# A change to a kernel

A Trainium2 kernel in raw Bass for eight cores. Each change is traced through the code before it is run; then its result is given, and at the end why.

## The inputs

From the reference program:

~~~python
D_MODEL = 1024
BATCH = 8
SEQ = 8192
DEPTH = 1
DEC_BATCH = 16
DEC_SEQ = 4096
PAST_LEN = 128
GRID_W = 64
N_MEM = 256
F_GROUPS = 4
F_GROUP_DIM = 96
F_WIDTH = F_GROUPS * F_GROUP_DIM
NA_HEADS = 6
NA_HEAD_DIM = 64
NA_WIDTH = NA_HEADS * NA_HEAD_DIM
CA_HEADS = 4
CA_HEAD_DIM = 64
CA_WIDTH = CA_HEADS * CA_HEAD_DIM
NA_KH_MAX = 8
NA_KW = 16
NA_QBLK = 16
NA_KBLK = 32
N_BRANCH = 3
IN_SPLITS = (F_WIDTH, F_WIDTH, 3 * NA_WIDTH, NA_WIDTH, CA_WIDTH, CA_WIDTH, N_BRANCH * D_MODEL)
IN_WIDTH = F_WIDTH * 2 + NA_WIDTH * 4 + CA_WIDTH * 2 + N_BRANCH * D_MODEL
EPS = 1e-6
NEG = -1e30
kernel_name = "hybrid_fnet_natten_memory_encoder"
def setup_inputs(seed: int = 0) -> dict:
    key = jax.random.key(seed)
    ks = jax.random.split(key, 16)
    f32 = jnp.float32
    nrm = lambda k, shape, s: jax.random.normal(k, shape, f32) * s
    return {
        "x_prompt": nrm(ks[0], (BATCH, SEQ, D_MODEL), 1.0),
        "x_sample": nrm(ks[1], (DEC_BATCH, DEC_SEQ, D_MODEL), 1.0),
        "mem_prompt": nrm(ks[2], (BATCH, N_MEM, D_MODEL), 1.0),
        "mem_sample": nrm(ks[3], (DEC_BATCH, N_MEM, D_MODEL), 1.0),
        "g_norm": 1.0 + nrm(ks[4], (DEPTH, D_MODEL), 0.02),
        "w_in": nrm(ks[5], (DEPTH, D_MODEL, IN_WIDTH), D_MODEL ** -0.5),
        "na_rpb": nrm(ks[6], (DEPTH, NA_HEADS, 2 * NA_KH_MAX - 1, 2 * NA_KW - 1), 0.1),
        "g_mem": 1.0 + nrm(ks[7], (DEPTH, D_MODEL), 0.02),
        "w_mem_kv": nrm(ks[8], (DEPTH, D_MODEL, 2 * CA_WIDTH), D_MODEL ** -0.5),
        "w_f_out": nrm(ks[9], (DEPTH, F_WIDTH, D_MODEL), F_WIDTH ** -0.5),
        "w_na_out": nrm(ks[10], (DEPTH, NA_WIDTH, D_MODEL), NA_WIDTH ** -0.5),
        "w_ca_out": nrm(ks[11], (DEPTH, CA_WIDTH, D_MODEL), CA_WIDTH ** -0.5),
        "w_out": nrm(ks[12], (DEPTH, D_MODEL, D_MODEL), D_MODEL ** -0.5),
        "g_final": 1.0 + nrm(ks[13], (D_MODEL,), 0.02),
    }
~~~

## The kernel

This version passes the check below. Parts that the changes do not touch are left out, as marked.

~~~python
import numpy as np
from contextlib import ExitStack
import concourse.bass as bass
import concourse.mybir as mybir
from concourse.bass_utils import run_bass_kernel_spmd
F32 = mybir.dt.float32
BF16 = mybir.dt.bfloat16
AF = mybir.ActivationFunctionType
ALU = mybir.AluOpType
D = 1024
EPS = 1e-6
NCORES = 8
# ... lines 13 to 18 stand in the diff
    def __len__(self):
        return len(self.a)
    def push(self, x):
# ... lines 22 to 50 left out
class Pool:
    def __init__(self, name, aps, psum=False, fifo=False):
        self.name = name
        self.aps = aps
        self.psum = psum
        self.fifo = fifo
        self.free = [(0.0, i) for i in range(len(aps))]
        self.prev = [[] for _ in aps]
# ... lines 59 to 66 stand in the diff
        self.buf = None
        self.w = []
        self.r = []
        self.users = []
        self.left = 0
        self.fin = 0.0
        self.free_t = 0.0
# ... lines 74 to 79 stand in the diff
    @property
    def a(self):
        return self.ap if self.pool is None else self.pool.aps[self.buf]
class Unit:
    __slots__ = ('eng', 'fns', 'deps', 'cost', 'sem', 'hint', 'tiles', 'writes', 'nbytes', 'users', 'ndep', 'ready', 'fin', 'done', 'dl')
class Trk:
    ENG = ['pe', 'act', 'dve', 'pool', 'sp']
    DMA_RATE = 300e3
    DMA_LAT = 2.2
    def __init__(self, nc, es):
        self.nc = nc
        self.es = es
        self.psem = {e: es.enter_context(nc.semaphore('prog_' + e)) for e in ['pe', 'act', 'dve', 'pool']}
        self.dsem = {}
        self.units = []
        self.hint = 0.0
    def hop(self, a, b):
        if a.sem is not None:
# ... lines 98 to 101 left out
    def op(self, eng, fns, cost, reads=(), writes=(), adds=(), alloc=(), after=(), dma=None, nbytes=0, hint=None):
        u = Unit()
        uid = len(self.units)
        deps = set(after)
        for t in reads:
            deps.update(t.w)
            if t.pool is not None and t.pool.psum:
                deps.update(t.r)
        for t in writes:
            deps.update(t.w)
            deps.update(t.r)
        deps.discard(uid)
        tiles = []
        for t in list(reads) + list(writes) + list(adds) + list(alloc):
            if t not in tiles:
                tiles.append(t)
        for t in reads:
            t.r.append(uid)
        for t in writes:
            t.w = [uid]
            t.r = []
        for t in adds:
            t.w.append(uid)
        for t in tiles:
            t.users.append(uid)
        u.eng = eng
        u.fns = fns if isinstance(fns, list) else [fns]
        u.deps = deps
        u.cost = cost
        u.sem = dma
        u.nbytes = nbytes
        u.hint = self.hint if hint is None else hint
        u.tiles = tiles
        u.writes = list(writes) + list(adds)
        u.users = []
        u.fin = None
        u.done = False
        self.units.append(u)
        return uid
    def dma(self, eng, out, in_, nbytes, sem, reads=(), writes=(), adds=(), after=(), hint=None):
        fn = lambda e, out=out, in_=in_: e.dma_start(out=out(), in_=in_())
# ... lines 143 to 148 stand in the diff
        t.buf = buf
# ... lines 150 to 156 stand in the diff
        E = self.ENG
        for i, u in enumerate(U):
            u.ndep = len(u.deps)
# ... lines 160 to 163 left out
        for i in range(n - 1, -1, -1):
# ... lines 165 to 170 left out
            if u.sem is not None:
# ... lines 172 to 182 left out
        left = n
        busy = {e: 0.0 for e in E}
        while left:
# ... lines 186 to 205 left out
            late = 0.0
            blocked = None
            need = [t for t in u.tiles if t.pool is not None and t.buf is None]
# ... lines 209 to 219 stand in the diff
            if blocked is not None:
                blocked.waiting.append(i)
                continue
# ... lines 223 to 226 left out
                pe_.push((late, d, i))
                continue
            woken = []
# ... lines 230 to 235 stand in the diff
                if p.fifo:
                    p.nextseq += 1
                    woken.append(p)
            if u.sem is not None:
                dma_free = max(dma_free, st) + u.nbytes / self.DMA_RATE
                fin = dma_free + self.DMA_LAT
                free_at[e] = st + (0.7 if e == 'pool' else 0.08)
            else:
                fin = st + u.cost
# ... lines 245 to 278 left out
    def emit(self):
# ... lines 280 to 283 left out
        for u in U:
            if u.sem is not None:
                name, t = u.sem
                u.sem = name if t is None else '%s_%d' % (name, t.buf)
                if u.sem not in self.dsem:
                    self.dsem[u.sem] = self.es.enter_context(nc.semaphore('d_' + u.sem))
# ... lines 290 to 292 left out
        for e in self.ENG:
            for i in order[e]:
                u = U[i]
                if u.sem is not None:
                    dcnt[u.sem] += 16
                    tok[i] = (u.sem, dcnt[u.sem])
# ... lines 299 to 302 left out
        for e in self.ENG:
            L = lists[e]
            wd = {}
            for i in order[e]:
# ... lines 307 to 317 left out
                for k, v in need.items():
# ... lines 319 to 321 left out
                    sem = self.psem[k] if k in self.psem else self.dsem[k]
                    L.append(lambda en, sem=sem, v=v: en.wait_ge(sem, v))
                for fn in u.fns[:-1]:
                    L.append(fn)
                if u.sem is not None:
                    sem = self.dsem[u.sem]
                    L.append(lambda en, fn=u.fns[-1], sem=sem: fn(en).then_inc(sem, 16))
                else:
                    sem = self.psem[e]
                    L.append(lambda en, fn=u.fns[-1], sem=sem: fn(en).then_inc(sem, 1))
            for k, v in list(cnt.items()) + list(dcnt.items()):
                if v > 0 and wd.get(k, 0) < v:
                    wd[k] = v
                    sem = self.psem[k] if k in self.psem else self.dsem[k]
                    L.append(lambda en, sem=sem, v=v: en.wait_ge(sem, v))
# ... lines 337 to 357 left out
def c_act(n):
    return 0.172 + n / 1200.0
def c_dve(n, per=1.0):
    return 0.155 + n / (960.0 * per)
def c_mm(n):
    return max(n, 62) / 2400.0 + 0.0025
KINDS = {
# ... lines 365 to 367 left out
def _consts():
# ... lines 369 to 373 left out
    for kind, L, nb in (('p', 128, 1), ('s', 64, 2)):
        H = L // 2 + 1
        N = 64 * L
# ... lines 377 to 384 left out
        c['f1_' + kind] = f.astype(np.float32)
        cc = np.arange(64)[:, None, None]
        k = np.arange(H)[None, :, None] + L * np.arange(64)[None, None, :]
        th = 2 * np.pi * ((cc * k) % N) / N
# ... lines 389 to 397 stand in the diff
        out.append((i // 49) * 96 + i % 49)
    for i in range(188):
        out.append((i // 47) * 96 + 96 - (1 + i % 47))
    return np.array(out)
def _build_etabs(rpb):
    kc = np.arange(64)[:, None]
    qc = np.arange(64)[None, :]
# ... lines 405 to 419 left out
def build_nc():
    nc = bass.Bass("TRN2", target_bir_lowering=False)
    dt_in = lambda name, shape: nc.dram_tensor(name, list(shape), F32, kind="ExternalInput").ap()
    xp = dt_in("xp", [8192, D])
    xs = dt_in("xs", [2, 4096, D])
    mem = dt_in("mem", [3, 256, D])
    gn = dt_in("gn", [128, 8])
    gmm = dt_in("gmm", [128, 8])
    gfin = dt_in("gfin", [128, D])
    w_in = dt_in("w_in", [D, 5888])
# ... lines 430 to 433 left out
    w_o = dt_in("w_o", [D, D])
    cst = {k: dt_in("c_" + k, v.shape) for k, v in _consts().items()}
# ... lines 436 to 439 left out
    kmd = nc.dram_tensor("kmd", [3, 128, 512], BF16).ap()
    vmd = nc.dram_tensor("vmd", [3, 128, 520], BF16).ap()
    with ExitStack() as es:
# ... lines 443 to 451 stand in the diff
        banks += [es.enter_context(nc.psum_tensor("ps%d" % i, [128, 512], F32))[:] for i in range(4)]
# ... lines 453 to 466 stand in the diff
            o = sm[0]
            sm[0] += (nbytes + 31) // 32 * 32
            return static(name, o, shape, dt)
        ident = small('ident', 256, [128, 128], BF16)
        gn_t = small('gn_t', 32, [128, 8], F32)
        gmm_t = small('gmm_t', 32, [128, 8], F32)
        sgn = small('sgn', 4, [128, 1], F32)
        mh = small('mh', 4, [128, 1], F32)
        SS = Pool('ss', [small('ss%d' % i, 4, [128, 1], F32).ap for i in range(4)])
        RD = Pool('rden', [small('rd%d' % i, 24, [128, 6], F32).ap for i in range(4)])
        o_KM = sm[0]
        f1 = {k: static('f1_' + k, o_KM + 256 * i, [128, 128], BF16) for i, k in enumerate(('p', 's'))}
        o = o_Y
        Wf1 = static('Wf1', o, [128, 8, 384], BF16); o += 6144
        cs96 = static('cs96', o, [96, 98], BF16); o += 224
# ... lines 482 to 487 left out
        def copy_op(eng, out, in_, n, reads, writes=(), adds=(), per=1.0, hint=None, scale=None):
# ... lines 489 to 496 left out
            return 'act' if cp_ctr[0] % 2 else 'dve'
        def load_cast(dst, dst_ap, src, rows, w, eng, scale=None, scale_tile=None, hint=None):
            s = Tile(X1)
# ... lines 500 to 511 stand in the diff
            T.op('pe', [lambda e, k=k: e.transpose(out=bv()[:, k, :], in_=xn.a[:, k * 128:(k + 1) * 128], identity=ident.a) for k in range(8)],
                 8 * c_mm(128), reads=[xn, ident], writes=[b], alloc=[hT])
            dst = (lambda: hT.a) if dst_ap is None else dst_ap
            if eng == 'act':
                T.op('act', lambda e: e.activation(out=dst(), in_=bv(), func=AF.Copy), c_act(1024), reads=[b], adds=[hT])
            else:
                T.op('dve', lambda e: e.tensor_copy(out=dst(), in_=bv()), c_dve(1024, 2.0), reads=[b], adds=[hT])
        def transpose_dma(dst, dst_ap, src, src_ap, nbytes, sem):
            T.op('sp', lambda e: e.dma_start_transpose(out=dst_ap(), in_=src_ap()), 0.0, reads=[src], writes=[dst], dma=(sem, dst), nbytes=2 * nbytes)
# ... lines 521 to 528 stand in the diff
            b = bank()
            wt = Tile(WFT)
            bv = lambda b=b: b.a.bitcast(BF16).rearrange("p (k t) -> p k t", k=8)
            T.op('pe', [lambda e, k=k, g=g, bv=bv: e.transpose(out=bv()[0:96, g, :], in_=Wf1.a[:, k, g * 96:(g + 1) * 96], identity=ident.a) for g in range(4)],
                 4 * c_mm(128), reads=[Wf1, ident], writes=[b], alloc=[wt])
            copy_op(alt(), lambda wt=wt: wt.a, lambda bv=bv: bv()[0:96, 0:4, :], 512, [b], writes=[wt])
            b2 = bank()
            T.op('pe', [lambda e, g=g, wt=wt, b2=b2: e.matmul(b2.a[:, g * 98:(g + 1) * 98], lhsT=wt.a[:, g, :], rhs=cs96.a, start=True, stop=True) for g in range(4)],
                 4 * c_mm(98), reads=[wt, cs96], writes=[b2])
            copy_op(alt(), lambda k=k: Wp.a[:, k, :].rearrange("p (ri g j) -> p g ri j", ri=2, g=4), lambda b2=b2: b2.a[:, 0:392].rearrange("p (g ri j) -> p g ri j", g=4, ri=2), 392, [b2], adds=[Wp])
# ... lines 539 to 552 stand in the diff
            T.hint = hint
# ... lines 554 to 563 stand in the diff
            for hp in range(2):
                b = bank()
                T.op('pe', [lambda e, k=k, hp=hp, b=b: e.matmul(b.a[:, 0:256], lhsT=Wkv.a[:, k, hp * 128:(hp + 1) * 128], rhs=mt.a[:, k, :], start=(k == 0), stop=(k == 7)) for k in range(8)],
                     8 * c_mm(256), reads=[mt, Wkv], writes=[b], alloc=[kt])
# ... lines 568 to 574 left out
            T.dma('sp', lambda: kmd[mi], lambda: kt.a.rearrange("p a b -> p (a b)"), 131072, ('kmd%d' % mi, None), reads=[kt], writes=[kmdt[mi]])
            T.dma('sp', lambda: vmd[mi], lambda: vt.a.rearrange("p a b c -> p (a b c)"), 133120, ('vmd%d' % mi, None), reads=[vt], writes=[vmdt[mi]])
        kmdt = [Tile() for _ in range(3)]
# ... lines 578 to 594 stand in the diff
                if half == 0:
                    pp = Tile(PAIR)
# ... lines 597 to 609 stand in the diff
            L, H = KINDS[kind]['L'], KINDS[kind]['H']
            nb = 128 // L
            S = 64 * L
            col0 = 0 if kind == 'p' else 8192
            Gs = []
            T.hint = base
            for q in range(2):
                G = Tile(G_pool[q])
                Gs.append(G)
                for c0 in range(0, 98, 4):
                    nch = min(4, 98 - c0)
# ... lines 621 to 624 left out
            for q in range(2):
                G = Gs[q]
                Y = Tile(Y_pool)
                for bb in range(nb):
                    for k0 in range(0, H, 4):
# ... lines 630 to 643 left out
                        if a1 > a0:
                            stop = L - a1
                            copy_op(alt(), lambda yv=yv, a0=a0, stop=stop: yv()[:, ::-1, ::-1, L - a0:stop:-1], lambda b=b, nk=nk, a0=a0, a1=a1, k0=k0: b.a[0:98, 0:nk * 128].rearrange("p (k d q) -> p d q k", k=nk, d=2)[:, :, :, a0 - k0:a1 - k0], (a1 - a0) * 128, [b], adds=[Y])
                T.dma('sp', lambda q=q: yT[q * 98:(q + 1) * 98, col0:col0 + 8192], lambda Y=Y: Y.a[0:98, 0, :], 98 * 16384, ('yTd', None), reads=[Y], adds=[ydt[kind]])
                for gi in range(2):
# ... lines 649 to 655 stand in the diff
        for mi in range(3):
            memory(mi, 130.0 + 12 * mi)
        early = [Wf1, cs96, Wkv]
        pools0 = {}
        def uids_of(*names):
            out = []
            for i, u in enumerate(T.units):
                for t in u.tiles:
                    if (t.pool is not None and t.pool.name in names) or (t.pool is None and t.sem in names):
                        out.append(i)
                        break
# ... lines 667 to 762 stand in the diff
            T.dma('sp', lambda: km.a.rearrange("p a b -> p (a b)"), lambda: kmd[mi], 131072, ('KmT', None), reads=[kmdt[mi]], writes=[km])
            T.dma('sp', lambda: vm.a.rearrange("p a b c -> p (a b c)"), lambda: vmd[mi], 133120, ('Vm', None), reads=[vmdt[mi]], writes=[vm])
            yk = ydt['p'] if mi == 0 else ydt['s']
# ... lines 766 to 784 stand in the diff
                T.op('dve', lambda e: e.scalar_tensor_tensor(out=th.a[:, 0:n], in0=th.a[:, 0:n], scalar=1.0, in1=b.a[:, 0:n], op0=ALU.add, op1=ALU.mult), c_dve(n), reads=[b, th], writes=[th])
            def attend_out(bo, nh, th, dst):
                n = nh * 64
# ... lines 788 to 792 left out
                T.op('dve', lambda e: e.tensor_tensor(out=hd(ab), in0=ov()[:, :, 0:64], in1=hd(th), op=ALU.mult), c_dve(n), reads=[bo, th], writes=[ab])
                transpose_dma(dst, lambda: dst.a, ab, lambda: ab.a[:, 0:n], n * 256, dst.pool.name)
            def tile(t):
# ... lines 796 to 802 stand in the diff
                elif t < 2:
                    taus = [0, 1, 2, 3]
                else:
                    taus = [nt - 4, nt - 3, nt - 2, nt - 1]
                Ps = []
                for tau in taus:
                    small_ = len(taus) == 5 and tau == t + 2
                    kt = K[tau]
# ... lines 811 to 833 left out
                bo = bank()
                nk = len(taus)
                T.op('pe', [lambda e, hh=hh, i=i, tau=tau: e.matmul(bo.a[:, hh * 65:(hh + 1) * 65], lhsT=Ps[i].a[:, (hh % 2) * 3 + hh // 2, :], rhs=V[tau].a[:, hh, :], start=(i == 0), stop=(i == nk - 1)) for hh in range(6) for i, tau in enumerate(taus)],
# ... lines 837 to 849 stand in the diff
                fns = []
                for hp in range(2):
# ... lines 852 to 856 left out
                for par in range(2):
                    bb = (b0, b1)[par]
                    T.op('act', lambda e, bb=bb, par=par: e.activation(out=pc.a[:, par * 512:(par + 1) * 512], in_=bb.a, func=AF.Exp, scale=0.125), c_act(512), reads=[bb], adds=[pc])
                bo2 = bank()
                T.op('pe', [lambda e, hh=hh, ck=ck: e.matmul(bo2.a[:, hh * 65:(hh + 1) * 65], lhsT=pc.a[:, ((hh % 2) * 4 + (hh // 2) * 2 + ck) * 128:((hh % 2) * 4 + (hh // 2) * 2 + ck + 1) * 128], rhs=vm.a[:, ck, hh, :], start=(ck == 0), stop=(ck == 1)) for hh in range(4) for ck in range(2)],
# ... lines 862 to 868 stand in the diff
                yb = Tile(YB)
# ... lines 870 to 889 stand in the diff
                             nkc * c_mm(512), reads=[act_, W_], writes=[by], after=[ug])
                        T.op('dve', lambda e, t2=t2, by=by: e.scalar_tensor_tensor(out=t2.a, in0=t2.a, scalar=1.0, in1=by.a, op0=ALU.add, op1=ALU.mult), c_dve(512), reads=[t2, by], writes=[t2])
                        if bi == 0:
# ... lines 893 to 899 left out
                for half in range(2):
                    ob = bank()
                    T.op('pe', [lambda e, k=k, half=half, ob=ob: e.matmul(ob.a, lhsT=mt.a[:, k * 128:(k + 1) * 128], rhs=Wo.a[:, k, half * 512:(half + 1) * 512], start=(k == 0), stop=(k == 7)) for k in range(8)],
                         8 * c_mm(512), reads=[mt, Wo], writes=[ob])
# ... lines 904 to 911 stand in the diff
                    front(t)
                if t >= 3:
                    T.hint = t_B + (g0 + t - 2) * T0
# ... lines 915 to 941 left out
    shared.update(_build_etabs(np.asarray(na_rpb, dtype=np.float32)[0]))
# ... lines 943 to 953 left out
~~~

## The check

Each version is built for the chip and then run in the instruction-level simulator with its race detector on. The run must end, and the outputs must be finite and agree with the reference within bounds. A version can fail by a data race, a semaphore race, a deadlock, NaN or inf, wrong values, a read of memory that it has not written, or a refusal by the build. The simulator fills memory that was never written with NaN and refuses most reads of bytes that still belong to an earlier tile. The race detector takes semaphore waits and drains, with what follows from them, as order. Queue order serves between TensorE's matmuls and transposes, except in the row-tile case below; on another engine it does not order a compute instruction's write after an earlier compute instruction's read, whatever the distance. It also counts as data races, when nothing orders them, two engines on one PSUM bank and 32-partition quadrant, reads included; two matmuls from different row tiles of one tiling mode into one bank and quadrant; and two Pool instructions in which different Q7 cores both read or both write the same 16 partitions, the cores being counted from each operand's start partition. A wait on an engine's compute instruction covers its earlier compute instructions. Most reads of SBUF or PSUM bytes last written under another tensor's name are refused, padding included.

## Change 1, to the kernel above

~~~diff
--- before.py
+++ after.py
@@ -13,6 +13,7 @@
 GM_OFF = 2432
 OFF = dict(gf=0, q=384, k=768, v=1152, gna=1536, qca=1920, gca=2176)
 BASE = 16512
+EPSCOL = 32.0 * EPS ** 0.5
 class Heap:
     def __init__(self):
         self.a = []
@@ -59,8 +60,9 @@
         self.waiting = []
         self.nseq = 0
         self.nextseq = 0
+        self.raw = set()
 class Tile:
-    __slots__ = ('pool', 'buf', 'seq', 'w', 'r', 'users', 'left', 'fin', 'free_t', 'prev', 'ap', 'sem')
+    __slots__ = ('pool', 'buf', 'seq', 'w', 'r', 'users', 'left', 'fin', 'free_t', 'prev', 'ap', 'sem', 'want')
     def __init__(self, pool=None, ap=None, sem=None):
         self.pool = pool
         self.ap = ap
@@ -74,6 +76,7 @@
         self.prev = []
         self.sem = sem
         self.seq = 0
+        self.want = None
         if pool is not None:
             self.seq = pool.nseq
             pool.nseq += 1
@@ -143,6 +146,8 @@
         return self.op(eng, fn, 0.0, reads=reads, writes=writes, adds=adds, after=after, dma=sem, nbytes=nbytes, hint=hint)
     def occupy(self, pool, buf, uids):
         uids = sorted(set(uids))
+        if not uids:
+            return
         pool.free = [x for x in pool.free if x[1] != buf]
         t = Tile()
         t.pool = pool
@@ -150,7 +155,6 @@
         t.users = list(uids)
         for i in uids:
             self.units[i].tiles.append(t)
-        return t
     def _order(self):
         U = self.units
         n = len(U)
@@ -209,11 +213,15 @@
             picks = []
             for t in need:
                 p = t.pool
-                if (p.fifo and t.seq != p.nextseq + len([x for x in picks if x[0].pool is p])) or len(p.free) <= len([x for x in picks if x[0].pool is p]):
+                if p.fifo and t.seq != p.nextseq + len([x for x in picks if x[0].pool is p]):
                     blocked = p
                     break
                 skip = [x[1] for x in picks if x[0].pool is p]
-                f = min(x for x in p.free if x not in skip)
+                fit = [x for x in p.free if x not in skip and (x[1] == t.want if t.want is not None else x[1] not in p.raw)]
+                if not fit:
+                    blocked = p
+                    break
+                f = min(fit)
                 picks.append((t, f))
                 if t in u.writes and f[0] > late:
                     late = f[0]
@@ -230,6 +238,7 @@
             for t, f in picks:
                 p = t.pool
                 p.free.remove(f)
+                p.raw.discard(f[1])
                 t.buf = f[1]
                 t.free_t = f[0]
                 t.prev = p.prev[f[1]]
@@ -389,9 +398,14 @@
         top = np.stack([np.cos(th), -np.sin(th)], 2)
         bot = np.stack([np.sin(th), np.cos(th)], 2)
         c['r_' + kind] = np.concatenate([top, bot], 0).reshape(128, H * 2 * 64).astype(np.float32)
+    c = {k: _half(v) for k, v in c.items()}
     c['sgn'] = np.concatenate([np.ones(64), -np.ones(64)]).reshape(128, 1).astype(np.float32)
-    c['ident'] = np.eye(128, dtype=np.float32)
+    c['ident'] = _half(np.eye(128))
     return c
+def _half(a):
+    u = np.ascontiguousarray(a, dtype=np.float32).view(np.uint32).astype(np.uint64)
+    u = ((u + 0x7FFF + ((u >> 16) & 1)) >> 16).astype(np.uint16)
+    return np.ascontiguousarray(u).view(np.float32)
 def _f_perm():
     out = []
     for i in range(196):
@@ -443,9 +457,15 @@
         T = Trk(nc, es)
         def at(name, off, shape, dt):
             return nc.alloc_sbuf_tensor_at(name, list(shape), dt, offset=BASE + off)
+        places = []
+        def size(shape, dt):
+            return int(np.prod(shape[1:])) * (2 if dt == BF16 else 4)
         def static(name, off, shape, dt):
+            places.append((name, off, size(shape, dt)))
             return Tile(ap=at(name, off, shape, dt)[:], sem=name)
         def pool(name, offs, shape, dt, **k):
+            for o in offs:
+                places.append((name, o, size(shape, dt)))
             return Pool(name, [at('%s_%d' % (name, i), o, shape, dt)[:] for i, o in enumerate(offs)], **k)
         pair_t = [es.enter_context(nc.psum_tensor("pp%d" % i, [128, 1024], F32)) for i in range(2)]
         banks = [p[:, i * 512:(i + 1) * 512] for p in pair_t for i in range(2)]
@@ -453,14 +473,15 @@
         PS = Pool('ps', banks, psum=True)
         PAIR = Pool('pair', [p[:] for p in pair_t], psum=True)
         bank = lambda: Tile(PS)
-        o_D, o_G, o_X, o_XN, o_HT, o_WP, o_Y, o_R, o_SM = 0, 50176, 100352, 124928, 131072, 137216, 143488, 176256, 209664
+        o_D, o_G, o_X, o_J, o_XN, o_HT, o_WP, o_Y, o_R, o_SM = 0, 50176, 100352, 120992, 123072, 129216, 137344, 143616, 176384, 209664
         D_pool = pool('Dsp', [o_D], [128, 196, 2, 64], BF16)
         G_pool = [pool('G%d' % q, [o_G + q * 25088], [128, 128, 98], BF16) for q in range(2)]
         Y_pool = pool('Yst', [o_Y], [128, 2, 8192], BF16)
         R_pool = pool('R', [o_R], [128, 2, 65 * 2 * 64], BF16)
-        X1 = pool('x1', [o_X + 4096 * i for i in range(6)], [128, D], F32)
+        X1 = pool('x1', [o_X + 4128 * i for i in range(5)], [128, D + 1], F32)
         XN1 = pool('xn1', [o_XN + 2048 * i for i in range(3)], [128, D], BF16)
         HT1 = pool('h1T', [o_HT + 2048 * i for i in range(3)], [128, 8, 128], BF16)
+        junk = static('junk', o_J, [128, D + 1], BF16)
         Wp = static('Wp', o_WP, [128, 8, 392], BF16)
         sm = [o_SM]
         def small(name, nbytes, shape, dt):
@@ -500,12 +521,17 @@
             T.dma('sp', lambda: s.a[0:rows, 0:w], lambda: src, rows * w * 4, ('x1', s), writes=[s], hint=hint)
             rd = [s] + ([scale_tile] if scale_tile is not None else [])
             copy_op(eng, dst_ap, lambda: s.a[0:rows, 0:w], w, rd, adds=[dst], per=2.0, hint=hint, scale=scale)
-        def rms(x, xn, alloc=()):
+        def rms(x, jk, alloc=()):
             ss = Tile(SS)
-            T.op('act', lambda e: e.activation(out=xn.a, in_=x.a, func=AF.Square, scale=1.0 / 32, accum_out=ss.a), c_act(1024) + 0.2, reads=[x], writes=[xn, ss], alloc=alloc)
-            T.op('dve', lambda e: e.tensor_scalar(out=ss.a, in0=ss.a, scalar1=EPS, scalar2=None, op0=ALU.add), 0.16, reads=[ss], writes=[ss])
-            T.op('pool', lambda e: e.tensor_tensor(out=ss.a, in0=ss.a, in1=mh.a, op=ALU.pow), 0.56, reads=[ss, mh], writes=[ss])
+            T.op('act', lambda e: e.activation(out=jk.a, in_=x.a, func=AF.Square, scale=1.0 / 32, accum_out=ss.a), c_act(1024) + 0.2, reads=[x], writes=[jk, ss], alloc=alloc)
+            T.op('pool', lambda e: e.tensor_tensor(out=ss.a, in0=ss.a, in1=mh.a, op=ALU.pow), 0.62, reads=[ss, mh], writes=[ss])
             return ss
+        def init(p, fn, hint=None):
+            for i in range(len(p.aps)):
+                t0 = Tile(p)
+                t0.want = i
+                p.raw.add(i)
+                T.op('pool', lambda e, t0=t0: fn(e, t0), 0.3, writes=[t0], hint=hint)
         def transpose_h(xn, hT, eng, dst_ap=None, adds=()):
             b = bank()
             bv = lambda: b.a.bitcast(BF16).rearrange("p (k t) -> p k t", k=8)
@@ -521,8 +547,9 @@
         T.hint = -100.0
         T.op('dve', lambda e: e.memset(mh.a, -0.5), 0.1, writes=[mh])
         T.dma('sp', lambda: gn_t.a, lambda: gn[:, :], 4096, ('gn', None), writes=[gn_t])
-        load_cast(ident, lambda: ident.a, cst['ident'][:, :], 128, 128, 'dve')
-        load_cast(cs96, lambda: cs96.a, cst['cs96'][:, :], 96, 98, 'dve')
+        T.dma('sp', lambda: ident.a.bitcast(F32), lambda: cst['ident'][:, :], 32768, ('ident', None), writes=[ident])
+        T.dma('sp', lambda: cs96.a.bitcast(F32), lambda: cst['cs96'][:, :], 18816, ('cs96', None), writes=[cs96])
+        init(X1, lambda e, t: e.memset(t.a[:, D:D + 1], EPSCOL), -100.0)
         for k in range(8):
             load_cast(Wf1, lambda k=k: Wf1.a[:, k, :], w_in[k * 128:(k + 1) * 128, 0:384], 128, 384, alt(), scale=gn_t.a[:, k:k + 1], scale_tile=gn_t)
         for k in range(8):
@@ -539,14 +566,11 @@
         T.dma('sp', lambda: sgn.a, lambda: cst['sgn'][:, :], 512, ('sgn', None), writes=[sgn], hint=20.0)
         T.dma('sp', lambda: gmm_t.a, lambda: gmm[:, :], 4096, ('gmm', None), writes=[gmm_t], hint=20.0)
         for k in ('p', 's'):
-            load_cast(f1[k], lambda k=k: f1[k].a, cst['f1_' + k][:, :], 128, 128, 'dve', hint=60.0)
-        def load_R(kind, hint):
-            H = KINDS[kind]['H']
-            n = H * 128
-            R = Tile(R_pool)
-            for o in range(0, n, 1024):
-                w = min(1024, n - o)
-                load_cast(R, lambda o=o, w=w: R.a[:, 0, o:o + w], cst['r_' + kind][:, o:o + w], 128, w, 'dve', hint=hint)
+            T.dma('sp', lambda k=k: f1[k].a.bitcast(F32), lambda k=k: cst['f1_' + k][:, :], 32768, ('f1' + k, None), writes=[f1[k]], hint=60.0)
+        def load_R(pool_, kind, hint):
+            n = KINDS[kind]['H'] * 128
+            R = Tile(pool_)
+            T.dma('sp', lambda: R.a[:, 0, 0:n].bitcast(F32), lambda: cst['r_' + kind][:, :], n * 256, ('R' + kind, None), adds=[R], hint=hint)
             T.op('dve', lambda e: e.tensor_scalar(out=R.a[:, 1, 0:n], in0=R.a[:, 0, 0:n], scalar1=sgn.a[:, 0:1], scalar2=None, op0=ALU.mult), c_dve(n, 4.0), reads=[R, sgn], adds=[R], hint=hint)
             return R
         def memory(mi, hint):
@@ -554,10 +578,10 @@
             mt = Tile(MT)
             for i in range(2):
                 x = Tile(X1)
-                T.dma('sp', lambda x=x: x.a, lambda i=i: mem[mi, i * 128:(i + 1) * 128, :], 524288, ('x1', x), writes=[x])
+                T.dma('sp', lambda x=x: x.a[:, 0:D], lambda i=i: mem[mi, i * 128:(i + 1) * 128, :], 524288, ('x1', x), writes=[x])
                 xn = Tile(XN1)
-                ss = rms(x, xn)
-                T.op('dve', lambda e, x=x, xn=xn, ss=ss: e.tensor_scalar(out=xn.a, in0=x.a, scalar1=ss.a, scalar2=None, op0=ALU.mult), c_dve(1024, 1.7), reads=[x, ss], writes=[xn])
+                ss = rms(x, junk)
+                T.op('dve', lambda e, x=x, xn=xn, ss=ss: e.tensor_scalar(out=xn.a, in0=x.a[:, 0:D], scalar1=ss.a, scalar2=None, op0=ALU.mult), c_dve(1024, 1.7), reads=[x, ss], writes=[xn])
                 transpose_h(xn, mt, 'dve', dst_ap=lambda i=i: mt.a[:, :, i * 128:(i + 1) * 128])
             kt = Tile(KMT)
             vt = Tile(VMT)
@@ -578,17 +602,17 @@
         vmdt = [Tile() for _ in range(3)]
         xp_c = xp.rearrange("(r c) d -> c r d", c=64)
         xs_c = xs.rearrange("b (r c) d -> c (b r) d", c=64)
-        TA = 2.1
+        TA = 1.85
         def stage_A(kind, base):
             Dt = Tile(D_pool)
             src = xp_c if kind == 'p' else xs_c
             for c in range(64):
                 T.hint = base + (c + 1) * TA
                 x = Tile(X1)
-                T.dma('sp', lambda x=x: x.a, lambda c=c: src[c], 524288, ('x1', x), writes=[x])
+                T.dma('sp', lambda x=x: x.a[:, 0:D], lambda c=c: src[c], 524288, ('x1', x), writes=[x])
                 xn = Tile(XN1)
-                ss = rms(x, xn)
-                T.op('dve', lambda e, x=x, xn=xn, ss=ss: e.tensor_scalar(out=xn.a, in0=x.a, scalar1=ss.a, scalar2=None, op0=ALU.mult), c_dve(1024, 1.7), reads=[x, ss], writes=[xn])
+                ss = rms(x, junk)
+                T.op('dve', lambda e, x=x, xn=xn, ss=ss: e.tensor_scalar(out=xn.a, in0=x.a[:, 0:D], scalar1=ss.a, scalar2=None, op0=ALU.mult), c_dve(1024, 1.7), reads=[x, ss], writes=[xn])
                 h = Tile(HT1)
                 transpose_h(xn, h, 'dve')
                 half = c % 2
@@ -597,13 +621,13 @@
                 T.op('pe', [lambda e, k=k, h=h, pp=pp, half=half: e.matmul(pp.a[:, half * 512:half * 512 + 392], lhsT=h.a[:, k, :], rhs=Wp.a[:, k, :], start=(k == 0), stop=(k == 7)) for k in range(8)],
                      8 * c_mm(392), reads=[h, Wp], adds=[pp])
                 if half == 1:
-                    eng = 'act' if (c // 2) % 2 else 'dve'
+                    eng = 'dve' if (c // 2) % 3 == 0 else 'act'
                     dst = lambda c=c: Dt.a.rearrange("p j ri c -> p ri j c")[:, :, :, c - 1:c + 1]
                     srcp = lambda pp=pp: pp.a.rearrange("p (c x) -> p c x", c=2)[:, :, 0:392].rearrange("p c (ri j) -> p ri j c", ri=2)
                     if eng == 'act':
-                        T.op('act', lambda e, dst=dst, srcp=srcp: e.activation(out=dst(), in_=srcp(), func=AF.Copy), 1.9, reads=[pp], adds=[Dt])
+                        T.op('act', lambda e, dst=dst, srcp=srcp: e.activation(out=dst(), in_=srcp(), func=AF.Copy), 0.86, reads=[pp], adds=[Dt])
                     else:
-                        T.op('dve', lambda e, dst=dst, srcp=srcp: e.tensor_copy(out=dst(), in_=srcp()), 1.9, reads=[pp], adds=[Dt])
+                        T.op('dve', lambda e, dst=dst, srcp=srcp: e.tensor_copy(out=dst(), in_=srcp()), 0.98, reads=[pp], adds=[Dt])
             return Dt
         ydt = {'p': Tile(), 's': Tile()}
         def stage_F(kind, Dt, R, base):
@@ -649,7 +673,7 @@
                     r0 = 196 + (2 * q + gi) * 47
                     T.dma('sp', lambda r0=r0: yT[r0:r0 + 48, col0:col0 + 8192], lambda Y=Y, gi=gi: Y.a[1 + 49 * gi:49 + 49 * gi, 1, :], 48 * 16384, ('yTm%d' % gi, None), reads=[Y], writes=[ydt[kind]])
         t_F = 64 * TA + 25.0
-        Rp = load_R('p', t_F - 20)
+        Rp = load_R(R_pool, 'p', t_F - 20)
         Dp = stage_A('p', 15.0)
         for k in range(8):
             load_cast(Wkv, lambda k=k: Wkv.a[:, k, :], w_kv[k * 128:(k + 1) * 128, :], 128, 512, alt(), scale=gmm_t.a[:, k:k + 1], scale_tile=gmm_t, hint=120.0)
@@ -667,96 +691,96 @@
             return out
         T.occupy(Y_pool, 0, uids_of('Wf1', 'cs96', 'Wkv', 'WfT', 'memT', 'kmt', 'vmt'))
         stage_F('p', Dp, Rp, t_F + 45)
-        Rs = load_R('s', t_F + 100)
+        RS_pool = pool('Rs', [o_R], [128, 2, 33 * 2 * 64], BF16)
+        T.occupy(RS_pool, 0, uids_of('R'))
+        Rs = load_R(RS_pool, 's', t_F + 100)
         Ds = stage_A('s', t_F + 15)
         t_F2 = t_F + 15 + 64 * TA
         stage_F('s', Ds, Rs, t_F2 + 45)
-        uD = uids_of('Dsp')
-        uG = [uids_of('G0'), uids_of('G1')]
-        uXW = uids_of('xn1', 'h1T', 'Wp')
+        first = list(places)
+        known = {}
+        def users_at(off, n):
+            names = frozenset(x[0] for x in first if x[1] < off + n and off < x[1] + x[2])
+            if names not in known:
+                known[names] = uids_of(*names) if names else []
+            return known[names]
+        def later(name, off, shape, dt):
+            p = pool(name, [off], shape, dt)
+            T.occupy(p, 0, users_at(off, size(shape, dt)))
+            return Tile(p)
+        def pool2(name, offs, shape, dt, **k):
+            p = pool(name, offs, shape, dt, **k)
+            for i, o in enumerate(offs):
+                T.occupy(p, i, users_at(o, size(shape, dt)))
+            return p
         for i in range(4):
             T.occupy(PS, i, uids_of('pair'))
-        uY = uids_of('Yst')
-        uR = uids_of('R')
-        uF1 = uids_of('f1_p', 'f1_s')
-        def later(name, off, shape, dt, uids):
-            p = pool(name, [off], shape, dt)
-            T.occupy(p, 0, uids)
-            t = Tile(p)
-            return t
-        def pool2(name, offs, shape, dt, uids, **k):
-            p = pool(name, offs, shape, dt, **k)
-            for i in range(len(offs)):
-                T.occupy(p, i, uids[i] if isinstance(uids[0], list) else uids)
-            return p
-        Win = [later('Win%d' % k, (o_D + 11008 * k) if k < 4 else (o_G + 25088 * ((k - 4) // 2) + 11008 * (k % 2)), [128, 5504], BF16, uD if k < 4 else uG[(k - 4) // 2]) for k in range(8)]
-        Wo = later('Wo', o_XN, [128, 8, D], BF16, uXW)
-        gf_t = later('gf_t', o_Y + 28672, [128, D], F32, uY)
-        Wf = later('Wf', o_Y, [128, 3, D], BF16, uY)
-        Wn = later('Wn', o_Y + 6144, [128, 3, D], BF16, uY)
-        Wc = later('Wc', o_Y + 12288, [128, 2, D], BF16, uY)
-        Tful = later('Tful', o_Y + 16384, [128, 6, 14, 64], BF16, uY)
-        Tm2 = later('Tm2', o_Y + 27136, [128, 6, 2, 64], BF16, uY)
+        WinA = [later('WinA%d' % k, o_D + 4864 * k, [128, 2432], BF16) for k in range(8)]
+        WinB = [later('WinB%d' % k, o_G + 512 + 6144 * k if k < 4 else o_G + 25088 + 6144 * (k - 4), [128, 3072], BF16) for k in range(8)]
+        Wo = later('Wo', o_R, [128, 8, D], BF16)
+        Tful = later('Tful', o_R + 16896, [128, 6, 14, 64], BF16)
+        Tm2 = later('Tm2', o_R + 27648, [128, 6, 2, 64], BF16)
+        gf_t = later('gf_t', o_R + 29184, [128, D], F32)
+        Wf = later('Wf', o_Y, [128, 3, D], BF16)
+        Wn = later('Wn', o_Y + 6144, [128, 3, D], BF16)
+        Wc = later('Wc', o_Y + 12288, [128, 2, D], BF16)
         t_W = t_F2 + 30
         T.hint = t_W
         wh = [t_W]
         def load_w(tile, dst, src, nk, ncols, scale=None, scale_t=None, col0=0):
             for k in range(nk):
-                for o in range(0, ncols, 1024 if ncols == D else 918):
-                    w = min(1024 if ncols == D else 918, ncols - o)
+                for o in range(0, ncols, 1024):
+                    w = min(1024, ncols - o)
                     wh[0] += 0.5
                     t = tile[k] if isinstance(tile, list) else tile
                     load_cast(t, lambda t=t, k=k, o=o, w=w: dst(t, k)[:, o:o + w], src[k * 128:(k + 1) * 128, col0 + o:col0 + o + w], 128, w, alt(),
                               scale=(scale_t.a[:, k:k + 1] if scale_t is not None else scale), scale_tile=scale_t, hint=wh[0])
-        load_w(Wo, lambda t, k: t.a[:, k, :], w_o, 8, D, scale=0.5)
-        load_w(Win, lambda t, k: t.a, w_in, 8, 5504, scale_t=gn_t, col0=384)
         n = 6 * 14 * 64
+        T.hint = t_F + 130
+        T.dma('sp', lambda: gf_t.a, lambda: gfin[:, :], 524288, ('gf', None), writes=[gf_t])
         for o in range(0, n, 896):
             s = Tile(X1)
-            wh[0] += 0.5
-            T.hint = wh[0]
             T.dma('sp', lambda s=s: s.a[:, 0:896], lambda o=o: ebd[:, o:o + 896], 458752, ('x1', s), writes=[s])
             T.op('act', lambda e, s=s, o=o: e.activation(out=Tful.a.rearrange("p h j q -> p (h j q)")[:, o:o + 896], in_=s.a[:, 0:896], func=AF.Exp), c_act(896), reads=[s], adds=[Tful])
         T.op('dve', lambda e: e.tensor_copy(out=Tm2.a, in_=Tful.a[:, :, 10:12, :]), c_dve(768, 2.0), reads=[Tful], writes=[Tm2])
         T.op('dve', lambda e: e.memset(Tm2.a[0:64, :, 1, :], 0.0), 0.4, writes=[Tm2])
+        load_w(WinA, lambda t, k: t.a, w_in, 8, 2432, scale_t=gn_t, col0=384)
+        load_w(WinB, lambda t, k: t.a, w_in, 8, 3072, scale_t=gn_t, col0=2816)
         load_w(Wf, lambda t, k: t.a[:, k, :], w_f, 3, D, scale=0.5)
         load_w(Wn, lambda t, k: t.a[:, k, :], w_n, 3, D, scale=0.5)
         load_w(Wc, lambda t, k: t.a[:, k, :], w_c, 2, D, scale=0.5)
-        T.dma('sp', lambda: gf_t.a, lambda: gfin[:, :], 524288, ('gf', None), writes=[gf_t], hint=wh[0])
-        uX = uids_of('x1')
-        XE = pool2('xe', [o_R], [128, D], F32, uR)
-        HT = pool2('hT', [o_R + 4096 + 2048 * i for i in range(4)], [128, 8, 128], BF16, uR)
-        XN = pool2('xn', [o_R + 12288], [128, D], BF16, uR)
-        PC = pool2('Pc', [o_R + 14336], [128, D], BF16, uR)
-        P4 = pool2('Pn', [o_R + 16384 + 1536 * i for i in range(6)], [128, 6, 128], BF16, uR, fifo=True)
-        P5 = pool2('P5', [o_R + 25600], [128, 6, 128], BF16, uR)
-        VR = pool2('Vr', [o_R + 27136 + 800 * i for i in range(6)], [128, 6, 65], BF16, uR)
-        KT = pool2('kT', [o_D + 44032 + 768 * i for i in range(6)], [128, 3, 128], BF16, uD)
-        QT = pool2('qT', [o_D + 48640, o_D + 49408, o_R + 31936], [128, 384], BF16, [uD, uD, uR])
-        TH = pool2('th', [o_G + 22016, o_G + 23552, o_G + 47104], [128, 384], F32, [uG[0], uG[0], uG[1]])
-        AB = pool2('act_b', [o_G + 48640, o_G + 49408], [128, 384], BF16, uG[1])
-        YB = pool2('ybuf', [o_XN + 16384, o_XN + 17152], [128, 384], BF16, uXW)
-        XL = pool2('xl', [o_X, o_X + 4096], [128, D], F32, uX)
-        T2 = pool2('th2', [o_X + 8192 + 2048 * i for i in range(4)], [128, 512], F32, uX)
-        MG = pool2('mrg', [o_X + 16384], [128, D], BF16, uX)
-        MTP = pool2('mT', [o_X + 18432], [128, D], BF16, uX)
-        FT = pool2('FT', [o_X + 20480 + 2048 * i for i in range(2)], [128, 3, 128], BF16, uX)
-        NT = pool2('NT', [o_X + 21248 + 2048 * i for i in range(2)], [128, 3, 128], BF16, uX)
-        CT = pool2('CT', [o_X + 22016 + 2048 * i for i in range(2)], [128, 2, 128], BF16, uX)
-        KM = pool2('KmT', [o_KM], [128, 2, 256], BF16, uF1)
-        VM = pool2('Vm', [o_KM + 1024], [128, 2, 4, 65], BF16, uF1)
-        def init(p, fn):
-            for i in range(len(p.aps)):
-                t0 = Tile(p)
-                T.op('pool', lambda e, t0=t0: fn(e, t0), 0.5, writes=[t0], hint=t_W)
-        init(VR, lambda e, t: e.memset(t.a[:, :, 64:65], 1.0))
-        init(P5, lambda e, t: e.memset(t.a, 0.0))
+        load_w(Wo, lambda t, k: t.a[:, k, :], w_o, 8, D, scale=0.5)
+        KT = pool2('kT', [o_D + 38912 + 768 * i for i in range(6)], [128, 3, 128], BF16)
+        TH = pool2('th', [o_D + 43520 + 1536 * i for i in range(3)], [128, 384], F32)
+        AB = pool2('act_b', [o_D + 48128 + 768 * i for i in range(2)], [128, 384], BF16)
+        XE = pool2('xe', [o_J], [128, D + 1], F32)
+        XN = pool2('xn', [o_J + 4128], [128, D + 1], BF16)
+        HT = pool2('hT', [o_J + 6208 + 2048 * i for i in range(4)], [128, 8, 128], BF16)
+        P5 = pool2('P5', [o_J + 14400], [128, 6, 128], BF16)
+        PC = pool2('Pc', [o_J + 15936], [128, D], BF16)
+        YB = pool2('ybuf', [o_J + 17984 + 768 * i for i in range(2)], [128, 384], BF16)
+        QT = pool2('qT', [o_J + 19520, o_J + 20288, o_D + 49664], [128, 384], BF16)
+        VR = pool2('Vr', [o_Y + 16384 + 800 * i for i in range(6)], [128, 6, 65], BF16)
+        P4 = pool2('Pn', [o_Y + 21184 + 1536 * i for i in range(6)], [128, 6, 128], BF16, fifo=True)
+        FT = pool2('FT', [o_Y + 30400, o_J + 21056], [128, 3, 128], BF16)
+        NT = pool2('NT', [o_Y + 31168, o_J + 21824], [128, 3, 128], BF16)
+        CT = pool2('CT', [o_Y + 31936, o_R + 16384], [128, 2, 128], BF16)
+        XL = pool2('xl', [o_X + 4128 * i for i in range(2)], [128, D + 1], F32)
+        T2 = pool2('th2', [o_X + 8256 + 2048 * i for i in range(4)], [128, 512], F32)
+        MG = pool2('mrg', [o_X + 16448], [128, D], BF16)
+        MTP = pool2('mT', [o_X + 18496], [128, D], BF16)
+        KM = pool2('KmT', [o_KM], [128, 2, 256], BF16)
+        VM = pool2('Vm', [o_KM + 1024], [128, 2, 4, 65], BF16)
+        init(VR, lambda e, t: e.memset(t.a[:, :, 64:65], 1.0), t_W)
+        init(P5, lambda e, t: e.memset(t.a, 0.0), t_W)
+        init(XE, lambda e, t: e.memset(t.a[:, D:D + 1], EPSCOL), t_W)
+        init(XL, lambda e, t: e.memset(t.a[:, D:D + 1], EPSCOL), t_W)
         T0 = 30.0
         t_B = wh[0] + 20
-        def mm8(b, n, h, col, off=0):
-            return [lambda e, k=k: e.matmul(b.a[:, off:off + n], lhsT=h.a[:, k, :], rhs=Win[k].a[:, col:col + n], start=(k == 0), stop=(k == 7)) for k in range(8)]
+        def mm8(b, n, h, col, off=0, W=WinA):
+            return [lambda e, k=k: e.matmul(b.a[:, off:off + n], lhsT=h.a[:, k, :], rhs=W[k].a[:, col:col + n], start=(k == 0), stop=(k == 7)) for k in range(8)]
         def mmf(b, h, col, nch):
-            return [lambda e, k=k, ch=ch: e.matmul(b.a[:, ch * 128:(ch + 1) * 128], lhsT=Win[k].a[:, col + ch * 128:col + (ch + 1) * 128], rhs=h.a[:, k, :], start=(k == 0), stop=(k == 7)) for ch in range(nch) for k in range(8)]
+            return [lambda e, k=k, ch=ch: e.matmul(b.a[:, ch * 128:(ch + 1) * 128], lhsT=WinA[k].a[:, col + ch * 128:col + (ch + 1) * 128], rhs=h.a[:, k, :], start=(k == 0), stop=(k == 7)) for ch in range(nch) for k in range(8)]
         def run_seq(xa, ya, yc0, nt, mi, g0):
             km, vm = Tile(KM), Tile(VM)
             T.hint = t_B + (g0 + 0.3) * T0
@@ -766,19 +790,19 @@
             H, K, V = {}, {}, {}
             def front(t):
                 x = Tile(XE)
-                T.dma('sp', lambda: x.a, lambda: xa[t * 128:(t + 1) * 128, :], 524288, ('xe', x), writes=[x])
+                T.dma('sp', lambda: x.a[:, 0:D], lambda: xa[t * 128:(t + 1) * 128, :], 524288, ('xe', x), writes=[x])
                 xn = Tile(XN)
                 h = H[t] = Tile(HT)
                 ss = rms(x, xn, alloc=[h])
-                T.op('dve', lambda e: e.tensor_scalar(out=xn.a, in0=x.a, scalar1=ss.a, scalar2=None, op0=ALU.mult), c_dve(1024, 1.7), reads=[x, ss], writes=[xn])
-                transpose_dma(h, lambda: h.a, xn, lambda: xn.a, 262144, 'hT')
+                T.op('dve', lambda e: e.tensor_scalar(out=xn.a[:, 0:D], in0=x.a[:, 0:D], scalar1=ss.a, scalar2=None, op0=ALU.mult), c_dve(1024, 1.7), reads=[x, ss], writes=[xn])
+                transpose_dma(h, lambda: h.a, xn, lambda: xn.a[:, 0:D], 262144, 'hT')
                 kt = K[t] = Tile(KT)
                 b = bank()
-                T.op('pe', mmf(b, h, OFF['k'], 3), 24 * c_mm(128), reads=[h] + Win, writes=[b], alloc=[kt])
+                T.op('pe', mmf(b, h, OFF['k'], 3), 24 * c_mm(128), reads=[h] + WinA, writes=[b], alloc=[kt])
                 copy_op('act', lambda: kt.a.rearrange("p c t -> p (c t)"), lambda: b.a[:, 0:384], 384, [b], writes=[kt])
                 v = V[t] = Tile(VR)
                 b2 = bank()
-                T.op('pe', mm8(b2, 384, h, OFF['v']), 8 * c_mm(384), reads=[h] + Win, writes=[b2], alloc=[v])
+                T.op('pe', mm8(b2, 384, h, OFF['v']), 8 * c_mm(384), reads=[h] + WinA, writes=[b2], alloc=[v])
                 copy_op('dve', lambda: v.a[:, :, 0:64], lambda: b2.a[:, 0:384].rearrange("p (h d) -> p h d", h=6), 384, [b2], writes=[v])
             def gate(b, n, th):
                 T.op('act', lambda e: e.activation(out=th.a[:, 0:n], in_=b.a[:, 0:n], func=AF.Tanh, scale=0.5), c_act(n), reads=[b], writes=[th])
@@ -796,7 +820,7 @@
                 h = H[t]
                 q = Tile(QT)
                 b = bank()
-                T.op('pe', mmf(b, h, OFF['q'], 3), 24 * c_mm(128), reads=[h] + Win, writes=[b], alloc=[q])
+                T.op('pe', mmf(b, h, OFF['q'], 3), 24 * c_mm(128), reads=[h] + WinA, writes=[b], alloc=[q])
                 copy_op('act', lambda: q.a, lambda b=b: b.a[:, 0:384], 384, [b], writes=[q])
                 if 2 <= t <= nt - 3:
                     taus = [t - 2, t - 1, t, t + 1, t + 2]
@@ -837,13 +861,13 @@
                      6 * nk * 0.031, reads=Ps + [V[tau] for tau in taus], writes=[bo])
                 th = Tile(TH)
                 b = bank()
-                T.op('pe', mm8(b, 384, h, OFF['gna']), 8 * c_mm(384), reads=[h] + Win, writes=[b], alloc=[th])
+                T.op('pe', mm8(b, 384, h, OFF['gna']), 8 * c_mm(384), reads=[h] + WinA, writes=[b], alloc=[th])
                 gate(b, 384, th)
                 n_ = Tile(NT)
                 attend_out(bo, 6, th, n_)
                 qc = Tile(QT)
                 b = bank()
-                T.op('pe', mmf(b, h, OFF['qca'], 2), 16 * c_mm(128), reads=[h] + Win, writes=[b], alloc=[qc])
+                T.op('pe', mmf(b, h, OFF['qca'], 2), 16 * c_mm(128), reads=[h] + WinA, writes=[b], alloc=[qc])
                 copy_op('act', lambda: qc.a[:, 0:256], lambda b=b: b.a[:, 0:256], 256, [b], writes=[qc])
                 b0, b1 = bank(), bank()
                 pc = Tile(PC)
@@ -862,7 +886,7 @@
                      8 * 0.031, reads=[pc, vm], writes=[bo2])
                 th = Tile(TH)
                 b = bank()
-                T.op('pe', mm8(b, 256, h, OFF['gca']), 8 * c_mm(256), reads=[h] + Win, writes=[b], alloc=[th])
+                T.op('pe', mm8(b, 256, h, OFF['gca']), 8 * c_mm(256), reads=[h] + WinA, writes=[b], alloc=[th])
                 gate(b, 256, th)
                 c_ = Tile(CT)
                 attend_out(bo2, 4, th, c_)
@@ -870,20 +894,20 @@
                 T.dma('sp', lambda: yb.a.rearrange("p (c t) -> p c t", c=3), lambda: yT[0:384, yc0 + t * 128:yc0 + (t + 1) * 128].rearrange("(c p) t -> p c t", p=128), 98304, ('yb', yb), reads=[yk], writes=[yb])
                 th2_ = Tile(TH)
                 b = bank()
-                T.op('pe', mmf(b, h, OFF['gf'], 3), 24 * c_mm(128), reads=[h] + Win, writes=[b], alloc=[th2_])
+                T.op('pe', mmf(b, h, OFF['gf'], 3), 24 * c_mm(128), reads=[h] + WinA, writes=[b], alloc=[th2_])
                 gate(b, 384, th2_)
                 f_ = Tile(FT)
                 T.op('dve', lambda e: e.tensor_tensor(out=f_.a.rearrange("p c t -> p (c t)"), in0=yb.a, in1=th2_.a, op=ALU.mult), c_dve(384), reads=[yb, th2_], writes=[f_])
                 xl = Tile(XL)
-                T.dma('sp', lambda: xl.a, lambda: xa[t * 128:(t + 1) * 128, :], 524288, ('xl', xl), writes=[xl])
+                T.dma('sp', lambda: xl.a[:, 0:D], lambda: xa[t * 128:(t + 1) * 128, :], 524288, ('xl', xl), writes=[xl])
                 mrg = Tile(MG)
                 for half in range(2):
                     acc = None
                     for bi, (act_, W_, nkc) in enumerate(((f_, Wf, 3), (n_, Wn, 3), (c_, Wc, 2))):
-                        col = GM_OFF + bi * 1024 + half * 512
+                        col = bi * 1024 + half * 512
                         t2 = Tile(T2)
                         bg = bank()
-                        ug = T.op('pe', mm8(bg, 512, h, col), 8 * c_mm(512), reads=[h] + Win, writes=[bg], alloc=[t2])
+                        ug = T.op('pe', mm8(bg, 512, h, col, W=WinB), 8 * c_mm(512), reads=[h] + WinB, writes=[bg], alloc=[t2])
                         T.op('act', lambda e, t2=t2, bg=bg: e.activation(out=t2.a, in_=bg.a, func=AF.Tanh, scale=0.5), c_act(512), reads=[bg], writes=[t2])
                         by = bank()
                         T.op('pe', [lambda e, kc=kc, by=by, act_=act_, W_=W_, half=half, nkc=nkc: e.matmul(by.a, lhsT=act_.a[:, kc, :], rhs=W_.a[:, kc, half * 512:(half + 1) * 512], start=(kc == 0), stop=(kc == nkc - 1)) for kc in range(nkc)],
@@ -904,8 +928,8 @@
                     T.op('dve', lambda e, half=half, ob=ob: e.tensor_tensor(out=xl.a[:, half * 512:(half + 1) * 512], in0=xl.a[:, half * 512:(half + 1) * 512], in1=ob.a, op=ALU.add), c_dve(512), reads=[xl, ob], writes=[xl])
                 junk = Tile(XN)
                 ss = rms(xl, junk)
-                T.op('dve', lambda e: e.scalar_tensor_tensor(out=xl.a, in0=xl.a, scalar=ss.a, in1=gf_t.a, op0=ALU.mult, op1=ALU.mult), c_dve(1024) + 0.07, reads=[xl, ss, gf_t], writes=[xl])
-                T.dma('pool', lambda: ya[t * 128:(t + 1) * 128, :], lambda: xl.a, 524288, ('out', xl), reads=[xl])
+                T.op('dve', lambda e: e.scalar_tensor_tensor(out=xl.a[:, 0:D], in0=xl.a[:, 0:D], scalar=ss.a, in1=gf_t.a, op0=ALU.mult, op1=ALU.mult), c_dve(1024) + 0.07, reads=[xl, ss, gf_t], writes=[xl])
+                T.dma('pool', lambda: ya[t * 128:(t + 1) * 128, :], lambda: xl.a[:, 0:D], 524288, ('out', xl), reads=[xl])
             for t in range(nt + 3):
                 if t < nt:
                     T.hint = t_B + (g0 + t + 1) * T0
~~~

### Trace

1. Hunks in order.
- `EPSCOL = 32.0 * EPS ** 0.5`.
- `Pool.raw` and `Tile.want`; slot choice by `fit`.
- `occupy` returns early on an empty list.
- `_half` packs bf16 pairs into F32 constants.
- `places` and `size` are recorded by `static` and `pool`.
- New offset map: X1 has 5 slots of `[128, D + 1]`, and `junk` sits at o_J.
- `rms` loses the DVE add. `init` moves up and gains `want`.
- ident, cs96, f1 and R load by direct DMA. R for 's' gets its own pool, `Rs`.
- Stage A copies split 1:2 between DVE and ACT.
- `users_at`, `later` and `pool2` derive occupants from byte overlap.
- Win splits into WinA and WinB. Most late buffers move, and the load order changes.
- `x.a[:, 0:D]` appears in the loads and multiplies of `x` where the tile is 1025 wide; Square takes the whole `x.a`.

2. Does the eps column give the right value? Square with scale 1/32 on 32·sqrt(EPS) gives EPS. The accumulator then holds mean square + EPS, which the removed DVE add used to form. The Pool pow now reads `ss` straight from the ACT unit through the `ss.w` dependency. The wait moves from DVE to ACT, and no wait on the removed unit is left over.

3. Who writes column 1024 before the first Square? `init(X1, ...)` makes five tiles with want 0..4 and puts each index in `raw`. A normal tile takes only `x[1] not in p.raw`. Slot 2, for instance, is refused until its memset unit picks it and `p.raw.discard(f[1])` runs. The next tile in that slot has `prev` = the memset's users, so its DMA waits on the memset and Square waits on the DMA. Later writers use `0:D`, `0:w` (w ≤ 1024) or `0:896`, so the column survives. XE and XL are new names over old bytes; each has its own `init`. The in-place adds into `xl` stop at 1024, and the final multiply uses `0:D`.

4. Can `raw` wedge the scheduler? An init blocked on its wanted slot joins `waiting`, as does a normal unit that finds only raw slots free. Both need a wake when a slot is released. The wake lines are left out. Each init only needs its own slot's occupant to finish, so no cycle exists in the dependencies. The fifo pool `Pn` has no init, so sequence order and `want` do not cross.

5. Shared `junk`: ACT writes it on every Square in stage A. `writes=[jk, ss]` adds `t.w` as a dependency, so each Square depends on the one before. Whether a same-engine dependency emits a wait stands in left-out lines; Tm2's copy then memset on DVE is of that same form. In `tile(t)`, `junk = Tile(XN)` is local to that function, so `memory` and `stage_A` still see the static. Its shape of 1025 matches `x.a`.

6. Packed constants.
- ident: 128 bf16 become 64 F32, and 128·64·4 = 32768.
- cs96: 98 become 49, and 96·49·4 = 18816.
- r_p: 8320 bf16 become 4160 F32 per row, and 128·4160·4 = n·256.
- r_s: 4224 become 2112.

All last dims are even, and all starts are multiples of 4. A little-endian view puts element 0 in the low half, as bf16 memory has it. The high half is a finite bf16, so no packed F32 is NaN; subnormals are only copied. There is no cast, so the sync queue is legal: the Trainium skill's DMA page ties only cast and accumulate to GpSimd. `sgn` is added after the packing and stays F32.

7. Early map in bytes. X1: 100352 + 5·4128 = 120992. junk: + 2050 = 123042, under 123072. XN: 129216. HT: 135360. Wp: 137344 + 6272 = 143616. Y: + 32768 = 176384. R: + 33280 = 209664. Nothing overlaps, and o_SM is unchanged.

8. Late map.
- D: WinA 8·4864 = 38912, kT to 43520, th to 48128, act_b to 49664, third qT to 50432. That last one runs 256 bytes into G0; WinB starts at 50688.
- WinB: 50688 + 24576 = 75264, then 75264 + 24576 = 99840.
- o_J: XE 4100 under 4128, XN to 6178, HT 6208 to 14400, P5 to 15936, Pc to 17984, ybuf to 19520, qT to 21056, FT to 21824, NT to 22592, which is 143584 and below 143616.
- Y: weights to 16384, VR to 21184, Pn to 30400, FT, NT, CT to 32448.
- R: Wo to 16384, CT to 16896, Tful to 27648, Tm2 to 29184, gf_t to 33280.
- X: xl to 8256, th2 to 16448, mrg to 18496, mT to 20544.

Transpose destinations at o_J+6208, o_J+21824, o_X+18496, o_Y+31168, o_Y+31936 and o_R+16384 are all multiples of 32, with BASE = 32·516.

9. Is the cache in `users_at` stale? `known` is keyed by names. Before `load_w`, `later` asks only about D, G, R/Rs and Y; their users are all created by then. `load_w` and Tful use X1 of the early names. The first query naming `x1` is `XL = pool2(...)`, after every load. `junk` and `xn1` are first asked at XE. So no cached list lacks a user.

10. Does each overlap find its occupants? QT slot 2 gives {Dsp, G0}. CT slot 1 at 16384..16896 gives {R, Rs}, because Rs is 2·4224·2 = 16896 long. Tful at 16896 gives R only, and Rs ends exactly there. KmT finds f1_p and f1_s. Vm, 1024 past o_KM, finds nothing, and nothing lies there. P5 at 135392..136928 falls in the hole before Wp, where the early return leaves the slot free. The pools in Y from left-out lines may or may not be in `places`; Yst tiles follow them by the earlier occupy, so waiting on Yst users covers them.

11. Rs against R: `T.occupy(RS_pool, 0, uids_of('R'))` comes after `stage_F('p')`, so every reader is in it. Rs is written over 0:n in both planes before it is read, under its own name.

12. Can ebd staging hold all X1 slots for ever? Hint t_F+130 = 273.4. Six chunks want five slots, and their Exp needs R released, that is stage F 'p'. That stage needs stage A 'p' (hints to 133), Wkv (120) and memory (130 to 154), all earlier. Stage F 'p' itself takes no X1 tile. WinA loads come from 307 on, after stage A 's' at 277. No cycle follows from these hints.

13. Win split: 384 + 2432 = 2816, and 2816 + 3072 = 5888. OFF['gca'] + 256 = 2432 fits WinA. `col = bi * 1024 + half * 512` peaks at 2560 + 512 = 3072 with `W=WinB`. All other products read WinA and list WinA in reads.

14. Stage A copies: pair 0 DVE, 1 and 2 ACT, 30 DVE, 31 ACT. Each pair tile has one reader, and destination columns c-1..c+1 are disjoint. Only costs and engine change.

15. Weighing: no fault followed. The riskiest new access is Square's read of column 1024 in reused X1, XE and XL slots, closed by `x[1] not in p.raw` together with `t.prev = p.prev[f[1]]`. What remains open is the unseen wake rule and the unseen same-engine wait on `junk`. The forecast is a pass.

Verdict before the run: it passes the check (chance of passing: 83 in 100).

### Result

The version passed the check.

## Why change 1 passed

A near version failed with a data race:

~~~text
RaceCondition: Single-core race (core 0)
WRITE(xn1_0_53) without proper synchronization with prior op WRITE(junk_59) which is Activation instruction #8, but this WRITE is only synchronized with Activation instructions through #5.
Prior Instruction I-42433 : ACT Activation out=[dt.bfloat16@junk_59_set:[[1025, 128], [1, 1025]], dt.float32@ss1_67_set:[[1, 128], [1, 1]]] in=[dt.float32@x1_4_52_set:[[1025, 128], [1, 1025]], 0, 0.03125, 0] func=ActivationFunctionType.Square  update:S[prog_act]++1
[cut]
~~~

From that version to this one (the hunks that bear on the fault; 5 others are left out):

~~~diff
--- before.py
+++ after.py
@@ -467,5 +474,5 @@
         PAIR = Pool('pair', [p[:] for p in pair_t], psum=True)
         bank = lambda: Tile(PS)
-        o_D, o_G, o_X, o_J, o_XN, o_HT, o_WP, o_Y, o_R, o_SM = 0, 50176, 100352, 120992, 123040, 129184, 137344, 143616, 176384, 209664
+        o_D, o_G, o_X, o_J, o_XN, o_HT, o_WP, o_Y, o_R, o_SM = 0, 50176, 100352, 120992, 123072, 129216, 137344, 143616, 176384, 209664
         D_pool = pool('Dsp', [o_D], [128, 196, 2, 64], BF16)
         G_pool = [pool('G%d' % q, [o_G + q * 25088], [128, 128, 98], BF16) for q in range(2)]
~~~

The rule comes from the code. `T.op` takes its dependencies only from the Tile objects a unit names and from its `after` list. `junk` is a static tile with no pool and `xn1` is a pool, and nothing in `occupy` ties the two, so only disjoint bytes keep them apart.

The wider `[128, D + 1]` BF16 tile takes 1025·2 = 2050 bytes. From `o_J` = 120992 it ends at 123042. Here `o_XN` = 123072, which leaves 30 bytes free.

The near version had `o_XN` = 123040, so the last `junk` element, column 1024, lay on the first two bytes of slot 0 of `xn1`. Its message names exactly that pair: a write of `xn1_0_53` against the earlier Square I-42433 writing `junk_59` with pattern `[1, 1025]`. The new write was synchronized with Activation only through #5, while the Square was #8. The later writer's instruction is cut; likely it is the DVE `tensor_scalar` into `xn.a`.

The near version also lacked `raw` and `want`. Its message says nothing of them, and a version with only that guard missing is not run. In this version `x[1] not in p.raw` and `t.want = i` make each slot's memset its first use, so Square's column 1024 is written first.

On a chip. No chip run of this version is shown, and a pass in the simulator leaves that open.

The trace in hindsight. Step 7 decided it: "123042, under 123072" is the comparison that the near version fails, 123042 against 123040. Step 3 closes the other new risk, the eps column. 

Step 15 names column 1024 as the riskiest access; the run shown broke on the border between `junk` and `xn1`, which step 7 had already closed. Steps 4, 5 and 10 rested in part on left-out lines: the wake rule, the same-engine wait on `junk`, and the pools in Y. The pass settles all three for the checker, and the cycle doubt of step 12 for this schedule.

To carry over. When a change widens a tile placed at a hand-written offset, add its size in bytes to its start and compare with the next offset, since here the dependencies between tiles of one map follow tile objects and not addresses.
